# A change to a kernel

A Trainium2 kernel in Tile. Each change is traced through the code before it is run; then its result is given, and at the end why.

## The inputs

From the reference program:

~~~python
D_MODEL = 1024
BATCH = 1
SEQ = 512
DEPTH = 1
DEC_BATCH = 8
DEC_SEQ = 4
PAST_LEN = 4096
PAGE_SIZE = 128
SSD_INNER = D_MODEL
SSD_HEAD_DIM = 64
SSD_HEADS = SSD_INNER // SSD_HEAD_DIM
SSD_GROUPS = 2
SSD_STATE = 64
SSD_CONV = 4
SSD_CONV_CH = SSD_INNER + 2 * SSD_GROUPS * SSD_STATE
MLSTM_INNER = D_MODEL
MLSTM_HEADS = 4
MLSTM_HEAD_DIM = MLSTM_INNER // MLSTM_HEADS
CHUNK = 128
D_FF = ((8 * D_MODEL // 3 + 255) // 256) * 256
FFN_CONV = 3
IN_SPLITS = (SSD_INNER, SSD_CONV_CH, SSD_HEADS, MLSTM_INNER, MLSTM_INNER, MLSTM_INNER,
             2 * MLSTM_HEADS, MLSTM_INNER, 2 * D_MODEL)
N_IN = SSD_INNER + SSD_CONV_CH + SSD_HEADS + 4 * MLSTM_INNER + 2 * MLSTM_HEADS + 2 * D_MODEL
ALPHA = (2 * DEPTH) ** 0.25
BETA = (8 * DEPTH) ** -0.25
EPS = 1e-5
kernel_name = "hybrid_ssd_mlstm_convffn_step"
_first_inputs = setup_inputs
_narrow_inputs = setup_inputs
~~~

The reference program's inputs, by name, type and shape:

~~~text
x_prompt: float32 [1, 512, 1024]
x_sample: float32 [8, 4, 1024]
state_ssd: float32 [1, 8, 16, 64, 64]
state_ssd_conv: float32 [1, 8, 3, 1280]
state_mlstm_c: float32 [1, 8, 4, 256, 256]
state_mlstm_n: float32 [1, 8, 4, 256]
state_mlstm_m: float32 [1, 8, 4]
state_ffn_conv: float32 [1, 8, 2, 5632]
w_in: float32 [1, 1024, 8472]
ssd_conv_w: float32 [1, 4, 1280]
ssd_conv_b: float32 [1, 1280]
ssd_dt_bias: float32 [1, 16]
ssd_a_log: float32 [1, 16]
ssd_d: float32 [1, 16]
ssd_norm_w: float32 [1, 1024]
mlstm_gate_b: float32 [1, 8]
mlstm_norm_w: float32 [1, 1024]
w_branch_a: float32 [1, 1024, 1024]
w_branch_b: float32 [1, 1024, 1024]
w_out: float32 [1, 1024, 1024]
ln1_g: float32 [1, 1024]
ln1_b: float32 [1, 1024]
ffn_w_up: float32 [1, 1024, 5632]
ffn_conv_w: float32 [1, 3, 5632]
ffn_conv_b: float32 [1, 5632]
ffn_w_down: float32 [1, 2816, 1024]
ln2_g: float32 [1, 1024]
ln2_b: float32 [1, 1024]
~~~

## The kernel

This version passes the check below. Parts that the changes do not touch are left out, as marked.

~~~python
from contextlib import ExitStack, contextmanager
import concourse.bass as bass
import concourse.tile as tile
from concourse import mybir
from concourse._compat import with_exitstack
F32 = mybir.dt.float32
F32R = mybir.dt.float32r
BF16 = mybir.dt.bfloat16
AF = mybir.ActivationFunctionType
ALU = mybir.AluOpType
PSUM = bass.MemoryType.PSUM
T = 544
TP = 512
HF = ((0, 272), (272, 544))
NB = 8
DFF = 2816
NF = DFF // 128
ALPHA = 2.0 ** 0.25
EPS = 1e-5
BIG = 2.0 ** 100
_P = {}
_n = 0
# ... lines 23 to 29 left out
NPRM = _n
_C = {}
# ... lines 32 to 39 left out
NCON = _n
@with_exitstack
def hybrid_step(ctx: ExitStack, tc: tile.TileContext, h):
    nc = tc.nc
    V, S, G, PE = nc.vector, nc.scalar, nc.gpsimd, nc.tensor
    con = ctx.enter_context(tc.tile_pool(name="con", bufs=1))
    wp = ctx.enter_context(tc.tile_pool(name="wp", bufs=2))
    kt = ctx.enter_context(tc.tile_pool(name="kt", bufs=1))
    pmm = ctx.enter_context(tc.tile_pool(name="pmm", bufs=4, space=PSUM))
    pms = ctx.enter_context(tc.tile_pool(name="pms", bufs=4, space=PSUM))
    def xt(name, dt=F32R):
        return kt.tile([128, T], dt, tag="x", name=name, bufs=16)
    def yt(shape, name, dt=F32):
        return kt.tile(shape, dt, tag="y", name=name, bufs=32)
    def qt(shape, name, dt=F32):
        return kt.tile(shape, dt, tag="q", name=name, bufs=12)
    def mm_ps(name="mm"):
        return pmm.tile([128, 512], F32, tag="mm", name=name)
    def ps(name="ps"):
        return pms.tile([128, 512], F32, tag="ps", name=name)
    def split(hi, lo, src, scale=None):
        if scale is None:
            S.copy(hi, src)
            V.tensor_sub(lo, src, hi.bitcast(F32))
        else:
            S.activation(hi, src, AF.Copy, scale=scale)
            V.scalar_tensor_tensor(lo, src, scale, hi.bitcast(F32), ALU.mult, ALU.subtract)
    def w_tiles():
        raw = wp.tile([128, 1024], F32, tag="raw", name="wraw", bufs=3)
        wh = wp.tile([128, 1024], F32R, tag="wh", name="wh", bufs=2)
        wl = wp.tile([128, 1024], F32R, tag="wl", name="wl", bufs=2)
        return raw, wh, wl
    side = []
    def aside(pieces, rate=1):
        side.append((pieces, rate))
    def load_w(src, n=1024, share=False):
        with tc.high_priority(offset=1000000):
            out = load_w_(src, n, share)
        for _ in range(side[0][1] if side else 0):
            if next(side[0][0], None) is None:
                side.pop(0)
                break
        return out
    def flush():
        while side:
            for _ in side.pop(0)[0]:
                pass
    @contextmanager
    def behind_weights():
        with tc.issue_after(last_split[0].ins), tc.issue_after(last_split[1].ins):
            yield
    last_split = [None, None]
    def load_w_(src, n, share):
        raw, wh, wl = w_tiles()
        nc.sync.dma_start(out=raw[:, :n], in_=src)
        last_split[0] = S.copy(wh[:, :n], raw[:, :n])
        m = 768 if share else n
        last_split[1] = V.tensor_sub(wl[:, :m], raw[:, :m], wh[:, :m].bitcast(F32))
        if m < n:
            G.tensor_sub(wl[:, m:n], raw[:, m:n], wh[:, m:n].bitcast(F32))
        return wh, wl
    def gemm_k(psl, w0, w1, x, first, last, halves=(0, 1)):
        xh, xl = x
        for p, hf in zip(psl, halves):
            a, b = HF[hf]
            PE.matmul(p[:, :272], w0, xh[:, a:b], start=first, stop=False)
            PE.matmul(p[:, :272], w0, xl[:, a:b], start=False, stop=False)
        for p, hf in zip(psl, halves):
            a, b = HF[hf]
            PE.matmul(p[:, :272], w1, xh[:, a:b], start=False, stop=last)
    def gemm(srcs, X, halves=(0, 1), share=False, bank=None):
        if not isinstance(srcs, list):
            srcs = [(srcs, 8)]
        psl = [(bank or mm_ps)() for _ in halves]
        kk = 0
        for src, nk in srcs:
            wh, wl = load_w(src, nk * 128, share)
            for k in range(nk):
                c = slice(k * 128, k * 128 + 128)
                gemm_k(psl, wh[:, c], wl[:, c], X[kk], kk == 0, kk == len(X) - 1, halves)
                kk += 1
        return psl
    epsc = con.tile([128, 4], F32, name="epsc")
    V.memset(epsc[:, 0:1], EPS)
    V.memset(epsc[:, 1:2], -0.5)
    V.memset(epsc[:, 2:3], 4 * EPS)
    warm = yt([128, 128], "warm", BF16)
    V.memset(warm, 1.0)
    S.copy(epsc[:, 3:4], epsc[:, 0:1])
    pwarm = ps("pwarm")
    for i in range(32):
        PE.matmul(pwarm[:, 0:128], warm, warm, start=True, stop=True)
    X = []
    psf = [[mm_ps(), mm_ps()] for _ in range(2)] + [[ps(), ps()] for _ in range(2)]
    prm = con.tile([128, NPRM], F32, name="prm")
    cst = con.tile([128, NCON], F32, name="cst")
    for k2 in range(4):
        raw, wh, wl = w_tiles()
        for k in (2 * k2, 2 * k2 + 1):
            c = slice((k % 2) * 512, (k % 2) * 512 + 512)
            xr = yt([128, T], "xraw")
            nc.sync.dma_start(out=xr, in_=h["xT"][k])
            nc.scalar.dma_start(out=raw[:, c], in_=h["w0"][k])
            X.append((xt("xh"), xt("xl")))
            S.copy(X[k][0], xr)
            if k == 0:
                V.tensor_copy(wh[:, c], raw[:, c])
            V.tensor_sub(X[k][1], xr, X[k][0].bitcast(F32))
            if k == 0:
                V.tensor_sub(wl[:, c], raw[:, c], wh[:, c].bitcast(F32))
            else:
                split(wh[:, c], wl[:, c], raw[:, c])
            for w, part in ((wh, 0), (wh, 1), (wl, 0)):
# ... lines 153 to 161 left out
    def P(name, i=None, n=1):
        a, b = _P[name]
        return prm[:, a:b] if i is None else prm[:, a + i : a + i + n]
    def C(name):
        a, b = _C[name]
        return cst[:, a:b]
    ident = C("ident")
    sela = con.tile([128, 16], F32R, name="sela")
    V.tensor_copy(sela, C("sela"))
    selw = con.tile([128, 4], F32R, name="selw")
    V.tensor_copy(selw, C("selm"))
    selm = con.tile([128, 4], F32R, name="selm")
    V.tensor_scalar(selm, C("selm"), -1.0, None, ALU.mult)
    identb = con.tile([128, 128], BF16, name="identb")
    V.tensor_copy(identb, ident)
    mneg32 = con.tile([128, 16, 32], BF16, name="mneg32")
    V.memset(mneg32, 0.0)
    V.tensor_scalar(
        mneg32[0:32], C("tri32")[0:32].unsqueeze(1).to_broadcast([32, 16, 32]), BIG, -BIG,
        ALU.mult, ALU.add,
    )
    w1 = h["w1"]
    OFF = dict(z=0, xs=8, q=15, k=23, v=31, o=39, ga=47, gb=55)
    mixp = ExitStack()
    big = mixp.enter_context(tc.tile_pool(name="big", bufs=1))
    work = mixp.enter_context(tc.tile_pool(name="work", bufs=1))
    def w2(shape, name, dt=F32):
        return work.tile(shape, dt, tag="w2", name=name, bufs=5)
    def w4(shape, name, dt=F32):
        return work.tile(shape, dt, tag="w4", name=name, bufs=3)
    def vmt(shape, name, dt=F32):
        return work.tile(shape, dt, tag="vm", name=name, bufs=1)
    def tiny(shape, name, dt=F32):
        return work.tile(shape, dt, tag="tiny", name=name, bufs=6)
    tm = big.tile([128, 5, 128], F32, name="tm")
    mHL = big.tile([128, T], F32R, name="mHL")
    wHL = big.tile([128, T], F32R, name="wHL")
    wcb = big.tile([128, 4, 12], F32, name="wcb")
    wse = big.tile([32, 4], F32, name="wse")
    dend = big.tile([32, 16], F32, name="dend")
    mo = big.tile([36, 9], F32, name="mo")
    smp = big.tile([128, 24, 32], F32, name="smp")
    def hl(dst, src, a):
        n = a.stop - a.start
        G.memset(dst.bitcast(F32), 0.0)
        S.copy(dst[0:n], src[a])
        (V if a.start else G).tensor_sub(dst[32 : 32 + n], src[a], dst[0:n].bitcast(F32))
    R = slice(32, 36)
    def row(n, name):
        return qt([n, T], name)
    rmask = row(36, "rmask")
    nc.scalar.dma_start(out=rmask, in_=h["rmask"])
    u = row(68, "u")
    for p, (a, b) in zip(psf[0], HF):
        V.tensor_scalar(
            u[:, a:b], p[0:68, :272], P("rb")[0:68], C("sgn")[0:68], ALU.add, ALU.mult
        )
    ea, w_, lw, z0 = (row(36, n) for n in ("ea", "w_", "lw", "z0"))
    G.memset(z0, 0.0)
    V.scalar_tensor_tensor(ea, u[0:36], -1.0, u[0:36], ALU.mult, ALU.max)
    S.preload_act_table_set("natural_log_exp_and_others")
    S.activation(ea, ea, AF.Exp, scale=-1.0)
    V.tensor_scalar(w_, ea, 1.0, None, ALU.add)
    S.activation(lw, w_, AF.Ln)
    V.scalar_tensor_tensor(w_, w_, -1.0, ea, ALU.add, ALU.subtract)
    V.tensor_scalar(ea, ea, -0.5, 1.0, ALU.mult, ALU.add)
    V.tensor_mul(w_, w_, ea)
    V.scalar_tensor_tensor(w_, u[0:36], 0.0, w_, ALU.max, ALU.subtract)
    sp = lw
    V.tensor_add(sp, w_, lw)
    rt = row(128, "rt")
    G.memset(rt, 0.0)
    V.tensor_copy(rt[0:16], sp[0:16])
# ... lines 235 to 237 left out
    V.tensor_scalar(dtar[0:16], sp[0:16], arow, -1.0, ALU.mult, ALU.mult)
    acs = row(16, "acs")
    V.tensor_tensor_scan(acs, rmask[0:16], dtar[0:16], 0.0, ALU.mult, ALU.add)
    ecs = row(16, "ecs")
    S.activation(ecs, acs, AF.Exp)
    V.tensor_copy(rt[64:80], acs)
    aHL = qt([128, 288], "aHL", F32R)
    G.memset(aHL.bitcast(F32), 0.0)
    ah = qt([16, T], "ah", F32R)
    S.copy(ah, acs)
    for r in range(2):
        o = aHL[:, 0:256].rearrange("p (c t) -> p c t", c=4)
        hi, fu = (
            x[:, 0:512].rearrange("p (c r t) -> p c r t", c=4, r=2)[:, :, r] for x in (ah.bitcast(F32), acs)
        )
        G.tensor_copy(o[64 * r : 64 * r + 16], hi)
        G.tensor_sub(o[64 * r + 32 : 64 * r + 48], fu, hi)
    G.tensor_copy(aHL[0:16, 256:288], ah[:, 512:544].bitcast(F32))
    G.tensor_sub(aHL[32:48, 256:288], acs[:, 512:544], ah[:, 512:544].bitcast(F32))
    aS = aHL[:, 256:288]
    eHL = qt([128, T], "eHL", F32R)
    hl(eHL, ecs, slice(0, 16))
    lf, bcu, gr = ea, w_, u
    V.tensor_scalar(lf[R], sp[R], -1.0, None, ALU.mult)
    V.tensor_tensor_scan(bcu[R], rmask[R], lf[R], 0.0, ALU.mult, ALU.add)
    V.tensor_copy(gr[R], u[64:68])
    V.tensor_sub(gr[R], gr[R], bcu[R])
    V.tensor_copy(rt[R], gr[R])
# ... lines 266 to 269 left out
    mrow, mt, mp, wi = lw, ea, w_, z0
    V.tensor_tensor_scan(mrow[R], z0[R], gr[R], 0.0, ALU.add, ALU.max)
    hl(mHL, mrow, R)
    V.tensor_add(mt[R], bcu[R], mrow[R])
    V.tensor_scalar(mp[R, 0:128], mrow[R, 0:128], -1.0, None, ALU.mult)
    V.tensor_sub(
        mp[R, 128:512].rearrange("p (c t) -> p c t", c=3),
        mt[R, 127:511:128].unsqueeze(2).to_broadcast([4, 3, 128]),
        mrow[R, 128:512].rearrange("p (c t) -> p c t", c=3),
    )
    V.tensor_sub(
        mp[R, 512:544].rearrange("p (c t) -> p c t", c=8),
        m0.unsqueeze(2).to_broadcast([4, 8, 4]),
        mrow[R, 512:544].rearrange("p (c t) -> p c t", c=8),
    )
    S.activation(wi[R], mp[R], AF.Exp)
    hl(wHL, wi, R)
    S.activation(rt[96:100], mt[R], AF.Exp, scale=-1.0)
    V.tensor_copy(mo[R, 0:1], mt[R, 511:512])
# ... lines 289 to 316 left out
    xs = [yt([128, T], "xs") for _ in range(8)]
    def conv(j, psl):
        raw = yt([128, 571], "craw")
        G.memset(raw[:, 0:3], 0.0)
        rs_ = raw[:, 515:571].rearrange("p (b i) -> p b i", b=8)
        G.tensor_copy(rs_[:, :, 0:3], hist[:, j])
        with tc.high_priority(offset=1000000):
# ... lines 324 to 337 left out
        dst = bt if j == 8 else ct if j == 9 else xs[j]
# ... lines 339 to 364 left out
    V.tensor_copy(dend, pt[0:32, 128 : 128 + 16])
    nc.gpsimd.dma_start(out=h["o_sconv"], in_=cvo)
    gps = (slice(0, 64), slice(64, 128))
    SM = slice(512, 544)
    btok = yt([128, 4, 128], "btok")
    pb = ps("pb")
    for c in range(4):
        PE.transpose(pb[:, c * 128 : c * 128 + 128], bt[:, c * 128 : c * 128 + 128], ident)
    S.copy(btok, pb.rearrange("p (c n) -> p c n", c=4))
    cbm = yt([128, 2, 4, 64], "cbm")
    for g in range(2):
        pb = ps("pb")
        for c in range(4):
            for r in range(2):
                tk = slice(c * 128 + r * 64, c * 128 + r * 64 + 64)
                PE.matmul(
                    pb[gps[r], c * 64 : c * 64 + 64], bt[gps[g], tk], ct[gps[g], tk], start=True, stop=True
                )
        V.tensor_mul(
            cbm[:, g], pb[:, 0:256].rearrange("p (c n) -> p c n", c=4),
            C("triq").unsqueeze(1).to_broadcast([128, 4, 64]),
        )
    def ssd_pair(j):
        px = ps("px")
        for c in range(4):
            PE.transpose(px[:, c * 128 : c * 128 + 128], xs[j][:, c * 128 : c * 128 + 128], ident)
        xdt = w2([128, 4, 2, 64], "xdt")
        V.tensor_mul(
            xdt, px.rearrange("p (c i e) -> p c i e", c=4, i=2),
            tm[:, 0:4, j:16:8].unsqueeze(3).to_broadcast([128, 4, 2, 64]),
        )
        sel = yt([128, 3, 2, 64], "sel", F32R)
        S.copy(
            sel, C("selb")[:, 6 * j : 6 * j + 6].rearrange("p (z m) -> p z m", z=3).unsqueeze(3).to_broadcast(
                [128, 3, 2, 64])
        )
        sel = sel.rearrange("p z m e -> p z (m e)")
        pl = ps("pl")
        p4 = pl.rearrange("p (i c t) -> p i c t", i=2, c=4)
        for i in range(2):
            PE.matmul(
                pl[:, 256 * i : 256 * i + 256], sel[:, i], aHL[:, 0:256], start=True, stop=True
            )
        ld = yt([128, 2, 4, 64], "ld")
        for i in range(2):
            asum = tm[:, 0:4, 64 + 8 * i + j : 65 + 8 * i + j].to_broadcast([128, 4, 64])
            V.tensor_tensor(ld[:, i], p4[:, i], asum, ALU.min)
            V.tensor_sub(ld[:, i], ld[:, i], asum)
        S.activation(ld, ld, AF.Exp)
        xdw = w2([128, 4, 2, 64], "xdw")
        for i in range(2):
            G.tensor_mul(xdw[:, :, i], xdt[:, :, i], ld[:, i, :, 63:64].to_broadcast([128, 4, 64]))
        V.tensor_mul(ld, ld, cbm)
        pe_ = ps("pe")
        PE.matmul(pe_, sel[:, 2], eHL[:, 0:512], start=True, stop=True)
        ch = yt([128, 512], "ch")
        V.tensor_mul(ch[:, 64:512], pe_[:, 64:512], ct[:, 64:512])
        cd = tiny([128, 8], "cd")
        V.tensor_copy(cd, pe_[:, 63:512:64])
        pst = [ps("pst") for _ in range(2)]
        for c in range(4):
            for r in range(2):
                for i in range(2):
                    PE.matmul(
                        pst[r][gps[i], c * 64 : c * 64 + 64], btok[gps[r], c, gps[i]], xdw[gps[r], c, i],
                        start=True, stop=True,
                    )
        hv = w2([128, 8, 64], "hv")
        V.tensor_copy(hv[:, 0], pst[0][:, 0:64])
        for k in range(1, 8):
            o = (k // 2) * 64
            V.scalar_tensor_tensor(
                hv[:, k], hv[:, k - 1], cd[:, k : k + 1], pst[k % 2][:, o : o + 64], ALU.mult, ALU.add
            )
        nc.gpsimd.dma_start(out=h["o_hp"][:, j], in_=hv[:, 7])
        py = [ps("py") for _ in range(2)]
        for c in range(4):
            for r in range(2):
                for i in range(2):
                    PE.matmul(
                        py[r][gps[i], c * 64 : c * 64 + 64], xdt[gps[r], c, i], ld[gps[r], i, c],
                        start=True, stop=True,
                    )
        po = ps("po")
        for k in range(1, 8):
            tk = slice(k * 64, k * 64 + 64)
            for i in range(2):
                PE.matmul(po[gps[i], tk], hv[gps[i], k - 1], ch[gps[i], tk], start=True, stop=True)
        x4 = xs[j][:, 0:512].rearrange("p (c r t) -> p c r t", c=4, r=2)
        for r in range(2):
            V.scalar_tensor_tensor(
                x4[:, :, r], x4[:, :, r], P("dd", j), py[r][:, 0:256].rearrange("p (c t) -> p c t", c=4),
                ALU.mult, ALU.add,
            )
        V.tensor_add(xs[j][:, 64:512], xs[j][:, 64:512], po[:, 64:512])
    for j in range(8):
        ssd_pair(j)
    def ssd_samples():
        h0 = []
        for b in range(8):
            t_ = yt([128, 8, 64], "h0")
            nc.sync.dma_start(out=t_, in_=h["h0"][b])
            h0.append(t_)
        btk = tiny([32, 128], "btk")
        pb0, pb1 = ps("pb0"), ps("pb1")
        PE.transpose(pb0[0:32, 0:128], bt[:, SM], ident)
        for g in range(2):
            PE.matmul((pb0, pb1)[g][0:32, 128:160], bt[gps[g], SM], ct[gps[g], SM], start=True, stop=True)
        S.copy(btk, pb0[0:32, 0:128])
        cb_ = tiny([32, 2, 32], "cbs")
        for g in range(2):
            V.tensor_mul(cb_[:, g], (pb0, pb1)[g][0:32, 128:160], C("tri32")[0:32])
        xdt = w4([32, 8, 2, 64], "xdts")
        for q in range(2):
            px = ps("px")
            for j in range(4):
                PE.transpose(px[0:32, j * 128 : j * 128 + 128], xs[4 * q + j][:, SM], ident)
            for i in range(2):
                V.tensor_mul(
                    xdt[:, 4 * q : 4 * q + 4, i],
                    px[0:32].rearrange("p (j i e) -> p j i e", j=4, i=2)[:, :, i],
                    tm[0:32, 4, 8 * i + 4 * q : 8 * i + 4 * q + 4].unsqueeze(2).to_broadcast([32, 4, 64]),
                )
        acm = yt([128, 16, 32], "acm", F32R)
        V.tensor_mul(
            acm, aS.bitcast(F32).unsqueeze(1).to_broadcast([128, 16, 32]),
            sela.bitcast(F32).unsqueeze(2).to_broadcast([128, 16, 32]),
        )
        sd = yt([128, 16, 32], "sd", F32R)
        V.tensor_scalar(
            sd, sela.bitcast(F32).unsqueeze(2).to_broadcast([128, 16, 32]), -1.0, None, ALU.mult
        )
        on = yt([128, 128], "on", F32R)
# ... lines 498 to 502 left out
        p3 = pl.rearrange("p (h t) -> p h t", h=16)
        PE.matmul(p3, on, acm, start=True, stop=False)
        PE.matmul(p3, am, sd, start=False, stop=False)
        PE.matmul(p3, identb, mneg32, start=False, stop=True)
        ld = yt([32, 16, 32], "lds")
        S.activation(ld, p3[0:32], AF.Exp)
        for g in range(2):
            V.tensor_mul(
                ld[:, 8 * g : 8 * g + 8], ld[:, 8 * g : 8 * g + 8],
                cb_[:, g].unsqueeze(1).to_broadcast([32, 8, 32]),
            )
        xw = w4([128, 2, 8, 64], "xw", F32R)
        for i in range(2):
            t_ = yt([32, 8, 64], "xdws")
            V.tensor_mul(
                t_, xdt[:, :, i], dend[:, 8 * i : 8 * i + 8].unsqueeze(2).to_broadcast([32, 8, 64])
            )
            S.copy(xw[0:32, i], t_)
            S.copy(xw[32:64, i], t_)
            V.tensor_sub(xw[64:96, i], t_, xw[0:32, i].bitcast(F32))
            V.tensor_sub(xw[96:128, i], t_, xw[0:32, i].bitcast(F32))
        bst = tiny([128, 128], "bst", F32R)
        S.copy(bst[0:32], btk)
        S.copy(bst[64:96], btk)
        V.tensor_sub(bst[32:64], btk, bst[0:32].bitcast(F32))
        V.tensor_sub(bst[96:128], btk, bst[0:32].bitcast(F32))
        btm = {}
        for g in range(2):
            for q in range(2):
                t_ = yt([128, 4, 128], "btm", F32R)
                G.memset(t_[:, :, gps[1 - g]].bitcast(F32), 0.0)
                V.tensor_mul(
                    t_[:, :, gps[g]], bst[:, gps[g]].bitcast(F32).unsqueeze(1).to_broadcast([128, 4, 64]),
                    C("bm")[:, 4 * q : 4 * q + 4].unsqueeze(2).to_broadcast([128, 4, 64]),
                )
                btm[g, q] = t_
        cs = [tiny([128, 32], "cs", F32R) for _ in range(2)]
        split(cs[0], cs[1], ct[:, SM])
        cm = []
        for q in range(2):
            t_ = yt([128, 4, 128], "cm", F32R)
            G.memset(t_.bitcast(F32), 0.0)
            for part in range(2):
                for g in range(2):
                    o = 64 * part + 32 * g
                    V.tensor_mul(
                        t_[gps[g], :, o : o + 32],
                        cs[part][gps[g]].bitcast(F32).unsqueeze(1).to_broadcast([64, 4, 32]),
                        C("bmq")[gps[g], 128 * q : 128 * q + 128].rearrange("p (b t) -> p b t", b=4),
                    )
            cm.append(t_)
        eg = tiny([16, 2, 2, 32], "eg")
        V.tensor_mul(
            eg, ecs[:, SM].unsqueeze(1).unsqueeze(1).to_broadcast([16, 2, 2, 32]),
            C("g2")[0:16].unsqueeze(1).unsqueeze(3).to_broadcast([16, 2, 2, 32]),
        )
        ee = tiny([16, 8, 8], "ee")
        V.tensor_mul(
            ee, ecs[:, 515:544:4].unsqueeze(1).to_broadcast([16, 8, 8]),
            C("m8")[0:16].unsqueeze(2).to_broadcast([16, 8, 8]),
        )
        pe_ = ps("pe")
        PE.matmul(pe_[:, 0:8], eg.rearrange("p a g t -> p (a g t)"), C("m8")[0:16], start=True, stop=True)
        PE.matmul(
            pe_[:, 8:72].rearrange("p (k b) -> p k b", k=8), C("selg")[0:16], ee, start=True, stop=True
        )
        cd = tiny([128, 72], "cds")
        V.tensor_copy(cd, pe_[:, 0:72])
        cde = cd[:, 8:72].rearrange("p (k b) -> p k b", k=8)
        po = ps("po")
        for b in range(8):
            hh_, hl_ = yt([128, 512], "hh", F32R), yt([128, 512], "hl", F32R)
            f = h0[b].rearrange("p k e -> p (k e)")
            split(hh_, hl_, f)
            for m_, st in ((hh_, b == 0), (hl_, False)):
                PE.matmul(po, cm[b // 4][:, b % 4], m_, start=st, stop=b == 7 and not st and m_ is hl_)
            pst = ps("pst")
            for g in range(2):
                PE.matmul(
                    pst, btm[g, b // 4][:, b % 4], xw[:, g].rearrange("p k e -> p (k e)"),
                    start=g == 0, stop=g == 1,
                )
            G.tensor_mul(h0[b], h0[b], cde[:, :, b : b + 1].to_broadcast([128, 8, 64]))
            V.tensor_add(f, f, pst)
            nc.gpsimd.dma_start(out=h["o_hs"][b], in_=h0[b])
        yo = yt([128, 8, 64], "yo")
        V.tensor_mul(
            yo, po.rearrange("p (k e) -> p k e", k=8), cd[:, 0:8].unsqueeze(2).to_broadcast([128, 8, 64])
        )
        py = ps("py")
        rg = C("rg").rearrange("p (g t) -> p g t", g=2)
        for j in range(8):
            for i in range(2):
                o = py[gps[i], j * 32 : j * 32 + 32]
                PE.matmul(o, xdt[:, j, i], ld[:, 8 * i + j], start=j == 0, stop=False)
        for j in range(8):
            for i in range(2):
                o = py[gps[i], j * 32 : j * 32 + 32]
                PE.matmul(o, yo[:, j], rg[:, i], start=False, stop=j == 7)
        for j in range(8):
            V.scalar_tensor_tensor(
                xs[j][:, SM], xs[j][:, SM], P("dd", j), py[:, j * 32 : j * 32 + 32], ALU.mult, ALU.add
            )
    ssd_samples()
    def qkv_head(hd):
        out = []
        for s in range(3):
            for d in range(2):
                j = 2 * hd + d
                psl = gemm(w1[OFF["qkv"[s]] + j], X)
                t_ = qt([128, T], "qkv"[s])
                for p, (a, b) in zip(psl, HF):
                    S.copy(t_[:, a:b], p[:, :272])
                G.tensor_copy(smp[:, 8 * s + j], t_[:, SM])
                out.append(t_)
        return out[0:2], out[2:4], out[4:6]
    heads = [qkv_head(hd) for hd in range(2)]
    sq = yt([128, T], "sqsum")
    Y = []
    for j in range(8):
        psl = gemm(w1[OFF["z"] + j], X)
        tz = yt([128, T], "tz")
        for p, (a, b) in zip(psl, HF):
            S.activation(tz[:, a:b], p[:, :272], AF.Tanh, scale=0.5)
            V.scalar_tensor_tensor(tz[:, a:b], tz[:, a:b], 1.0, p[:, :272], ALU.add, ALU.mult)
        V.tensor_mul(xs[j], xs[j], tz)
        if j == 0:
            S.activation(sq, xs[j], AF.Square)
        else:
            s2 = yt([128, T], "sq2")
            S.activation(s2, xs[j], AF.Square)
            G.tensor_add(sq, sq, s2)
        yh, yl = yt([128, T], "yh", F32R), yt([128, T], "yl", F32R)
        split(yh, yl, xs[j], scale=P("nw", j))
        Y.append((yh, yl))
    rsa = big.tile([128, T], F32, name="rsa")
    for i, (a, b) in enumerate(HF):
        pq = ps("pq")
        PE.matmul(pq[:, :272], C("mean"), sq[:, a:b], start=True, stop=True)
        S.activation(rsa[:, a:b], pq[:, :272], AF.Ln, bias=epsc[:, 2:3])
    S.activation(rsa, rsa, AF.Exp, scale=-0.5)
    hmt = []
    def o_gate(js):
        for j in js:
            psl = gemm(w1[OFF["o"] + j], X)
            t_ = yt([128, T], "hmt")
            for p, (a, b) in zip(psl, HF):
                S.activation(t_[:, a:b], p[:, :272], AF.Tanh, scale=0.5)
            V.tensor_scalar(t_, t_, 1.0, P("mw", j), ALU.add, ALU.mult)
            hmt.append(t_)
# ... lines 653 to 734 left out
        def product(p, terms):
            for i, ((ah, al), (bh, bl)) in enumerate(terms):
                last = i == len(terms) - 1
                PE.matmul(p, ah, bh, start=i == 0, stop=False)
                PE.matmul(p, ah, bl, start=False, stop=False)
                PE.matmul(p, al, bh, start=False, stop=last)
# ... lines 741 to 904 left out
    def branch_a(j):
        pg = gemm(w1[OFF["ga"] + j], X)
        t_ = yt([128, T], "av")
        for p, (a, b) in zip(pg, HF):
            S.activation(t_[:, a:b], p[:, :272], AF.Tanh, scale=0.5)
        V.scalar_tensor_tensor(t_, t_, 1.0, rsa, ALU.add, ALU.mult)
        pa = gemm(h["wa"][j], Y)
        for p, (a, b) in zip(pa, HF):
            V.tensor_mul(t_[:, a:b], t_[:, a:b], p[:, :272])
        av.append(t_)
    aside(mlstm_head(0, *heads[0]), 2)
    o_gate(range(6))
    flush()
    for hd in (1, 2):
        aside(mlstm_head(hd, *heads[hd]), 2)
        heads.append(qkv_head(hd + 1))
        flush()
    aside(mlstm_head(3, *heads[3]), 3)
    aside(mlstm_samples(), 2)
    o_gate(range(6, 8))
    for j in range(8):
        branch_a(j)
    gb = []
    def gate_b(j):
        pg = gemm(w1[OFF["gb"] + j], X)
        t_ = qt([128, T], "gb")
        for p, (a, b) in zip(pg, HF):
            ins = S.activation(t_[:, a:b], p[:, :272], AF.Tanh, scale=0.5)
        gb.append(t_)
        return ins
    gate_b(0)
    gate_b(1)
    gate_b(2)
    flush()
    H = []
    for j in range(8):
        hh, hl_ = yt([128, T], "hh", F32R), yt([128, T], "hl", F32R)
        split(hh, hl_, hmt[j], scale=0.5)
        H.append((hh, hl_))
    M = []
    for j in range(8):
        if j < 5:
            last_tanh = gate_b(j + 3)
        if j == 1:
            xres = [qt([128, T], "xres") for _ in range(8)]
            for k in range(8):
                nc.gpsimd.dma_start(out=xres[k], in_=h["xT"][k])
        t_ = gb[j]
        pb = gemm(h["wb"][j], H)
        for p, (a, b) in zip(pb, HF):
            V.scalar_tensor_tensor(t_[:, a:b], t_[:, a:b], 1.0, p[:, :272], ALU.add, ALU.mult)
        V.tensor_add(t_, t_, av[j])
        mh, ml = yt([128, T], "mh", F32R), yt([128, T], "ml", F32R)
        split(mh, ml, t_, scale=0.5)
# ... lines 959 to 961 left out
    fp = ffn.enter_context(tc.tile_pool(name="fp", bufs=1))
    def ft(shape, name):
        return fp.tile(shape, F32, tag="fw", name=name, bufs=12)
    def lt(name, bufs):
        return fp.tile([128, 272], F32, tag=name, name=name, bufs=bufs)
    table = "natural_log_exp_and_others"
    class Norm:
        def __init__(self, r, hf, emit, sums, n):
            self.n = n
            self.r, self.hf, self.emit = r, hf, emit
            self.split = emit is emit1
            self.sum, self.sq = (t[:, slice(*HF[hf])] for t in sums)
        def before(self, k):
            if k >= self.n:
                V.scalar_tensor_tensor(self.r[k], self.r[k], ALPHA, self.neg, ALU.mult, ALU.add)
        def tile(self, k, p):
            if k < self.n:
                V.scalar_tensor_tensor(self.r[k], self.r[k], ALPHA, p, ALU.mult, ALU.add)
                if k == 0:
                    G.tensor_copy(self.sum, self.r[0])
                else:
                    G.tensor_add(self.sum, self.sum, self.r[k])
                if k == self.n - 1:
                    self.centre()
            else:
                V.tensor_add(self.r[k], self.r[k], p)
                self.late(k)
        def centre(self):
            c = ps("pcen")[:, :272]
            PE.matmul(c, C("ones"), self.sum, start=True, stop=True)
            self.neg = self.sum
            V.tensor_scalar(self.neg, c, -1.0 / (128 * self.n), None, ALU.mult)
            for k in range(self.n):
                V.tensor_add(self.r[k], self.r[k], self.neg)
                s = self.sq if k == 0 else lt("lsq", 2)
                S.activation(s, self.r[k], AF.Square)
                if k:
                    G.tensor_add(self.sq, self.sq, s)
        def late(self, k):
            s = lt("lsq", 2)
            S.activation(s, self.r[k], AF.Square)
            if k == self.n:
                self.dl, self.va = ps("pdel")[:, :272], ps("pvar")[:, :272]
            PE.matmul(self.dl, C("mean"), self.r[k], start=k == self.n, stop=k == 7)
            if k < 7:
                G.tensor_add(self.sq, self.sq, s)
            else:
                PE.matmul(self.va, C("mean"), self.sq, start=True, stop=False)
                PE.matmul(self.va, C("mean"), s, start=False, stop=True)
# ... lines 1011 to 1029 left out
        def finish_aside(self, n):
            def pieces():
                it = self.finish(n)
                while True:
                    with behind_weights():
                        if next(it, None) is None:
                            return
                    yield 1
            aside(pieces())
        def finish_now(self):
            for _ in self.finish(8):
                pass
    JW, JD = 1, 7
    X1 = [(xt("x1h"), xt("x1l")) for _ in range(8)]
    def emit1(k, hf, x, rs):
        b = P("b1", k)
        V.scalar_tensor_tensor(x, x, P("g1", k), rs, ALU.mult, ALU.mult)
        hi, lo = (t[:, slice(*HF[hf])] for t in X1[k])
        S.activation(hi, x, AF.Identity, bias=b)
        V.scalar_tensor_tensor(lo, x, b, hi.bitcast(F32), ALU.add, ALU.subtract)
    def in_order(product, ln, n):
        for j in range(n):
            product(ln, j)
        for j in range(n, 8):
            product(ln[:1], j)
        ln[0].finish_aside(2 if n < 3 else 4)
        for j in range(n, 8):
            product(ln[1:], j)
        flush()
    def wo(lns, j):
        for ln in lns:
            ln.before(j)
        psl = gemm(h["wo"][j], M, [ln.hf for ln in lns], len(lns) == 1)
        for ln, p in zip(lns, psl):
            ln.tile(j, p[:, :272])
# ... lines 1065 to 1069 left out
    fh = fp.tile([128, 44, 8, 2], F32, name="fh")
    nc.gpsimd.dma_start(out=fh, in_=h["fconv"])
    fo = fp.tile([128, 44, 18], F32, name="fo")
    def up_raw(j):
        raw = ft([128, 562], "fraw")
        G.memset(raw[:, 0:2], 0.0)
        G.tensor_copy(raw[:, 514:562].rearrange("p (b i) -> p b i", b=8)[:, :, 0:2], fh[:, j])
        return raw
    def up_a(raw, p):
        S.copy(raw[:, 2:274], p[:, :272])
    def up_b(raw, p, j):
        rs_ = raw[:, 514:562].rearrange("p (b i) -> p b i", b=8)
        S.copy(raw[:, 274:514], p[:, :240])
        S.copy(rs_[:, :, 2:6], p[:, 240:272].rearrange("p (b i) -> p b i", b=8))
        G.tensor_copy(fo[:, j, 0:2], raw[:, 512:514])
        G.tensor_copy(fo[:, j, 2:18].rearrange("p (b i) -> p b i", b=8), rs_[:, :, 4:6])
# ... lines 1086 to 1089 left out
        for t in range(1, 3):
            V.scalar_tensor_tensor(
                acc[:, 0:560], raw[:, t : t + 560], P("fw", 3 * j + t), acc[:, 0:560], ALU.mult, ALU.add
            )
        return acc
    HS = []
    def up_out(gate, val):
        ins = S.activation(gate[:, 0:560], gate[:, 0:560], AF.Silu)
        hp = ft([128, T], "hp")
        V.tensor_mul(hp[:, 0:512], gate[:, 0:512], val[:, 0:512])
        sv = [x[:, 514:562].rearrange("p (b i) -> p b i", b=8)[:, :, 0:4] for x in (gate, val)]
        V.tensor_mul(hp[:, 512:544].rearrange("p (b i) -> p b i", b=8), sv[0], sv[1])
        new = qt if len(HS) < 6 else yt
        hi, lo = new([128, T], "fh_", F32R), new([128, T], "fl_", F32R)
        split(hi, lo, hp)
        HS.append((hi, lo))
        return ins
    NA = 3
    raws = {}
    ln[1].finish_aside(2)
    for f in range(NA):
        for j in (f, f + NF):
            raws[j] = up_raw(j)
            up_a(raws[j], gemm(h["wu"][j], X1, (0,), True)[0])
    flush()
    for f in range(NF):
        accs = []
        for j in (f, f + NF):
            if f < NA:
                accs.append(up_b(raws[j], gemm(h["wu"][j], X1, (1,), True)[0], j))
            else:
                psl = gemm(h["wu"][j], X1)
                raw = up_raw(j)
                up_a(raw, psl[0])
                accs.append(up_b(raw, psl[1], j))
        last_silu = up_out(*accs)
    nc.gpsimd.dma_start(out=h["o_fconv"], in_=fo)
    r2 = [[ft([128, 2, 272], "r2") for _ in range(4)] for _ in range(2)]
    def emit2(k, hf, x, rs):
        g, b = P("g2", k), P("b2", k)
        if k < 6:
            V.scalar_tensor_tensor(x, x, g, rs, ALU.mult, ALU.mult)
            S.activation(x, x, AF.Identity, bias=b)
        else:
            G.tensor_mul(x, x, rs)
            V.tensor_scalar(x, x, g, b, ALU.mult, ALU.add)
        if k % 2:
            nc.sync.dma_start(out=h["o_y"][hf, k // 2], in_=r2[hf][k // 2])
    def down(lns, j):
        srcs = [(h["wd"][j, :, 0:1024], 8), (h["wd"][j, :, 1024:2048], 8), (h["wd"][j, :, 2048:2816], 6)]
        for ln in lns:
            x = [t[:, slice(*HF[ln.hf])].bitcast(F32) for t in X1[j]]
            G.tensor_add(ln.r[j], x[0], x[1])
            ln.before(j)
        psl = gemm(srcs, HS, [ln.hf for ln in lns], len(lns) == 1)
        for ln, p in zip(lns, psl):
            ln.tile(j, p[:, :272])
# ... lines 1147 to 1156 left out
    def put(name, a):
        lo, hi = _C[name]
        a = np.asarray(a, np.float32)
        assert a.shape[1] == hi - lo, name
        c[: a.shape[0], lo:hi] = a
# ... lines 1162 to 1187 left out
_OUTS = {
# ... lines 1189 to 1191 left out
def kernel(**inputs):
# ... lines 1193 to 1198 left out
    def blocks(w):
        K, N = w.shape
        return np.ascontiguousarray(
            w.reshape(K // 128, 128, N // 128, 128).transpose(2, 1, 0, 3).reshape(N // 128, 128, K)
        )
    def chan(v):
        return v.reshape(-1, 128).T
# ... lines 1206 to 1218 left out
    w0 = np.concatenate([small, xbc[:, 1024:], xbc[:, :128]], 1)
# ... lines 1220 to 1227 left out
    def put(name, val):
        lo, hi = _P[name]
        prm[: val.shape[0], lo:hi] = val
# ... lines 1231 to 1268 left out
    for name, arr in d.items():
        arrays[f"in_{name}"] = arr
        hd[name] = nc.dram_tensor(f"in_{name}", arr.shape, F32, kind="ExternalInput").ap()
    for name, shape in _OUTS.items():
        hd[name] = nc.dram_tensor(f"out_{name}", shape, F32, kind="ExternalOutput").ap()
# ... lines 1274 to 1297 left out
~~~

## The check

Each version is built for the chip and then run in the instruction-level simulator with its race detector on. The run must end, and the outputs must be finite and agree with the reference within bounds. A version can fail by a data race, a semaphore race, a deadlock, NaN or inf, wrong values, a read of memory that it has not written, or a refusal by the build. The simulator fills memory that was never written with NaN and refuses most reads of bytes that still belong to an earlier tile. Tile gives a tile its slot at its first write; tiles of one tag take their slots in the order in which the code first writes them, while other ready work may be reordered; a deadlock over slots is found when the kernel is built.

## Change 1, to the kernel above

~~~diff
--- before.py
+++ after.py
@@ -50,7 +50,7 @@
     def xt(name, dt=F32R):
         return kt.tile([128, T], dt, tag="x", name=name, bufs=16)
     def yt(shape, name, dt=F32):
-        return kt.tile(shape, dt, tag="y", name=name, bufs=32)
+        return kt.tile(shape, dt, tag="y", name=name, bufs=31)
     def qt(shape, name, dt=F32):
         return kt.tile(shape, dt, tag="q", name=name, bufs=12)
     def mm_ps(name="mm"):
@@ -98,26 +98,28 @@
         if m < n:
             G.tensor_sub(wl[:, m:n], raw[:, m:n], wh[:, m:n].bitcast(F32))
         return wh, wl
-    def gemm_k(psl, w0, w1, x, first, last, halves=(0, 1)):
-        xh, xl = x
+    def gemm_k(psl, w, xs, first, last, halves):
         for p, hf in zip(psl, halves):
             a, b = HF[hf]
-            PE.matmul(p[:, :272], w0, xh[:, a:b], start=first, stop=False)
-            PE.matmul(p[:, :272], w0, xl[:, a:b], start=False, stop=False)
-        for p, hf in zip(psl, halves):
-            a, b = HF[hf]
-            PE.matmul(p[:, :272], w1, xh[:, a:b], start=False, stop=last)
+            for i, x in enumerate(xs):
+                PE.matmul(
+                    p[:, :272], w, x[:, a:b], start=first and i == 0, stop=last and i == len(xs) - 1
+                )
     def gemm(srcs, X, halves=(0, 1), share=False, bank=None):
         if not isinstance(srcs, list):
             srcs = [(srcs, 8)]
         psl = [(bank or mm_ps)() for _ in halves]
-        kk = 0
+        k0 = 0
         for src, nk in srcs:
             wh, wl = load_w(src, nk * 128, share)
-            for k in range(nk):
-                c = slice(k * 128, k * 128 + 128)
-                gemm_k(psl, wh[:, c], wl[:, c], X[kk], kk == 0, kk == len(X) - 1, halves)
-                kk += 1
+            for w, low in ((wh, False), (wl, True)):
+                for k in range(nk):
+                    xh, xl = X[k0 + k]
+                    gemm_k(
+                        psl, w[:, k * 128 : k * 128 + 128], (xh,) if low else (xh, xl),
+                        k0 + k == 0 and not low, k0 + k == len(X) - 1 and low, halves,
+                    )
+            k0 += nk
         return psl
     epsc = con.tile([128, 4], F32, name="epsc")
     V.memset(epsc[:, 0:1], EPS)
@@ -196,16 +198,18 @@
     tm = big.tile([128, 5, 128], F32, name="tm")
     mHL = big.tile([128, T], F32R, name="mHL")
     wHL = big.tile([128, T], F32R, name="wHL")
+    aHL = big.tile([128, 288], F32R, name="aHL")
+    eHL = big.tile([128, TP], F32R, name="eHL")
     wcb = big.tile([128, 4, 12], F32, name="wcb")
     wse = big.tile([32, 4], F32, name="wse")
     dend = big.tile([32, 16], F32, name="dend")
     mo = big.tile([36, 9], F32, name="mo")
     smp = big.tile([128, 24, 32], F32, name="smp")
-    def hl(dst, src, a):
+    def hl(dst, src, a, m=T):
         n = a.stop - a.start
         G.memset(dst.bitcast(F32), 0.0)
-        S.copy(dst[0:n], src[a])
-        (V if a.start else G).tensor_sub(dst[32 : 32 + n], src[a], dst[0:n].bitcast(F32))
+        S.copy(dst[0:n], src[a, 0:m])
+        (V if a.start else G).tensor_sub(dst[32 : 32 + n], src[a, 0:m], dst[0:n].bitcast(F32))
     R = slice(32, 36)
     def row(n, name):
         return qt([n, T], name)
@@ -241,9 +245,8 @@
     ecs = row(16, "ecs")
     S.activation(ecs, acs, AF.Exp)
     V.tensor_copy(rt[64:80], acs)
-    aHL = qt([128, 288], "aHL", F32R)
     G.memset(aHL.bitcast(F32), 0.0)
-    ah = qt([16, T], "ah", F32R)
+    ah = row(16, "ah").bitcast(F32R)
     S.copy(ah, acs)
     for r in range(2):
         o = aHL[:, 0:256].rearrange("p (c t) -> p c t", c=4)
@@ -255,8 +258,9 @@
     G.tensor_copy(aHL[0:16, 256:288], ah[:, 512:544].bitcast(F32))
     G.tensor_sub(aHL[32:48, 256:288], acs[:, 512:544], ah[:, 512:544].bitcast(F32))
     aS = aHL[:, 256:288]
-    eHL = qt([128, T], "eHL", F32R)
-    hl(eHL, ecs, slice(0, 16))
+    hl(eHL, ecs, slice(0, 16), TP)
+    ecS = big.tile([16, 32], F32, name="ecS")
+    G.tensor_copy(ecS, ecs[:, 512:544])
     lf, bcu, gr = ea, w_, u
     V.tensor_scalar(lf[R], sp[R], -1.0, None, ALU.mult)
     V.tensor_tensor_scan(bcu[R], rmask[R], lf[R], 0.0, ALU.mult, ALU.add)
@@ -384,7 +388,8 @@
             cbm[:, g], pb[:, 0:256].rearrange("p (c n) -> p c n", c=4),
             C("triq").unsqueeze(1).to_broadcast([128, 4, 64]),
         )
-    def ssd_pair(j):
+    pairs = {}
+    def ssd_a(j):
         px = ps("px")
         for c in range(4):
             PE.transpose(px[:, c * 128 : c * 128 + 128], xs[j][:, c * 128 : c * 128 + 128], ident)
@@ -405,6 +410,8 @@
             PE.matmul(
                 pl[:, 256 * i : 256 * i + 256], sel[:, i], aHL[:, 0:256], start=True, stop=True
             )
+        pe_ = ps("pe")
+        PE.matmul(pe_, sel[:, 2], eHL, start=True, stop=True)
         ld = yt([128, 2, 4, 64], "ld")
         for i in range(2):
             asum = tm[:, 0:4, 64 + 8 * i + j : 65 + 8 * i + j].to_broadcast([128, 4, 64])
@@ -415,12 +422,13 @@
         for i in range(2):
             G.tensor_mul(xdw[:, :, i], xdt[:, :, i], ld[:, i, :, 63:64].to_broadcast([128, 4, 64]))
         V.tensor_mul(ld, ld, cbm)
-        pe_ = ps("pe")
-        PE.matmul(pe_, sel[:, 2], eHL[:, 0:512], start=True, stop=True)
         ch = yt([128, 512], "ch")
         V.tensor_mul(ch[:, 64:512], pe_[:, 64:512], ct[:, 64:512])
         cd = tiny([128, 8], "cd")
         V.tensor_copy(cd, pe_[:, 63:512:64])
+        pairs[j] = xdt, ld, xdw, ch, cd
+    def ssd_b(j):
+        xdt, ld, xdw, ch, cd = pairs[j]
         pst = [ps("pst") for _ in range(2)]
         for c in range(4):
             for r in range(2):
@@ -429,14 +437,6 @@
                         pst[r][gps[i], c * 64 : c * 64 + 64], btok[gps[r], c, gps[i]], xdw[gps[r], c, i],
                         start=True, stop=True,
                     )
-        hv = w2([128, 8, 64], "hv")
-        V.tensor_copy(hv[:, 0], pst[0][:, 0:64])
-        for k in range(1, 8):
-            o = (k // 2) * 64
-            V.scalar_tensor_tensor(
-                hv[:, k], hv[:, k - 1], cd[:, k : k + 1], pst[k % 2][:, o : o + 64], ALU.mult, ALU.add
-            )
-        nc.gpsimd.dma_start(out=h["o_hp"][:, j], in_=hv[:, 7])
         py = [ps("py") for _ in range(2)]
         for c in range(4):
             for r in range(2):
@@ -445,25 +445,43 @@
                         py[r][gps[i], c * 64 : c * 64 + 64], xdt[gps[r], c, i], ld[gps[r], i, c],
                         start=True, stop=True,
                     )
-        po = ps("po")
+        hv = yt([128, 8, 64], "hv")
+        V.tensor_copy(hv[:, 0], pst[0][:, 0:64])
         for k in range(1, 8):
-            tk = slice(k * 64, k * 64 + 64)
-            for i in range(2):
-                PE.matmul(po[gps[i], tk], hv[gps[i], k - 1], ch[gps[i], tk], start=True, stop=True)
+            o = (k // 2) * 64
+            V.scalar_tensor_tensor(
+                hv[:, k], hv[:, k - 1], cd[:, k : k + 1], pst[k % 2][:, o : o + 64], ALU.mult, ALU.add
+            )
+        nc.gpsimd.dma_start(out=h["o_hp"][:, j], in_=hv[:, 7])
         x4 = xs[j][:, 0:512].rearrange("p (c r t) -> p c r t", c=4, r=2)
         for r in range(2):
             V.scalar_tensor_tensor(
                 x4[:, :, r], x4[:, :, r], P("dd", j), py[r][:, 0:256].rearrange("p (c t) -> p c t", c=4),
                 ALU.mult, ALU.add,
             )
+        pairs[j] = hv, ch
+    def ssd_c(j):
+        hv, ch = pairs.pop(j)
+        po = ps("po")
+        for k in range(1, 8):
+            tk = slice(k * 64, k * 64 + 64)
+            for i in range(2):
+                PE.matmul(po[gps[i], tk], hv[gps[i], k - 1], ch[gps[i], tk], start=True, stop=True)
         V.tensor_add(xs[j][:, 64:512], xs[j][:, 64:512], po[:, 64:512])
-    for j in range(8):
-        ssd_pair(j)
+    def ssd_pairs():
+        for j in range(10):
+            if j > 1:
+                ssd_c(j - 2)
+            if j < 8:
+                ssd_a(j)
+            if 0 < j < 9:
+                ssd_b(j - 1)
+            yield 1
     def ssd_samples():
         h0 = []
-        for b in range(8):
+        def load():
             t_ = yt([128, 8, 64], "h0")
-            nc.sync.dma_start(out=t_, in_=h["h0"][b])
+            nc.gpsimd.dma_start(out=t_, in_=h["h0"][len(h0)])
             h0.append(t_)
         btk = tiny([32, 128], "btk")
         pb0, pb1 = ps("pb0"), ps("pb1")
@@ -485,6 +503,7 @@
                     px[0:32].rearrange("p (j i e) -> p j i e", j=4, i=2)[:, :, i],
                     tm[0:32, 4, 8 * i + 4 * q : 8 * i + 4 * q + 4].unsqueeze(2).to_broadcast([32, 4, 64]),
                 )
+        yield 1
         acm = yt([128, 16, 32], "acm", F32R)
         V.tensor_mul(
             acm, aS.bitcast(F32).unsqueeze(1).to_broadcast([128, 16, 32]),
@@ -511,6 +530,7 @@
                 ld[:, 8 * g : 8 * g + 8], ld[:, 8 * g : 8 * g + 8],
                 cb_[:, g].unsqueeze(1).to_broadcast([32, 8, 32]),
             )
+        yield 1
         xw = w4([128, 2, 8, 64], "xw", F32R)
         for i in range(2):
             t_ = yt([32, 8, 64], "xdws")
@@ -521,6 +541,7 @@
             S.copy(xw[32:64, i], t_)
             V.tensor_sub(xw[64:96, i], t_, xw[0:32, i].bitcast(F32))
             V.tensor_sub(xw[96:128, i], t_, xw[0:32, i].bitcast(F32))
+        yield 1
         bst = tiny([128, 128], "bst", F32R)
         S.copy(bst[0:32], btk)
         S.copy(bst[64:96], btk)
@@ -536,6 +557,9 @@
                     C("bm")[:, 4 * q : 4 * q + 4].unsqueeze(2).to_broadcast([128, 4, 64]),
                 )
                 btm[g, q] = t_
+        load()
+        load()
+        yield 1
         cs = [tiny([128, 32], "cs", F32R) for _ in range(2)]
         split(cs[0], cs[1], ct[:, SM])
         cm = []
@@ -553,12 +577,12 @@
             cm.append(t_)
         eg = tiny([16, 2, 2, 32], "eg")
         V.tensor_mul(
-            eg, ecs[:, SM].unsqueeze(1).unsqueeze(1).to_broadcast([16, 2, 2, 32]),
+            eg, ecS.unsqueeze(1).unsqueeze(1).to_broadcast([16, 2, 2, 32]),
             C("g2")[0:16].unsqueeze(1).unsqueeze(3).to_broadcast([16, 2, 2, 32]),
         )
         ee = tiny([16, 8, 8], "ee")
         V.tensor_mul(
-            ee, ecs[:, 515:544:4].unsqueeze(1).to_broadcast([16, 8, 8]),
+            ee, ecS[:, 3:32:4].unsqueeze(1).to_broadcast([16, 8, 8]),
             C("m8")[0:16].unsqueeze(2).to_broadcast([16, 8, 8]),
         )
         pe_ = ps("pe")
@@ -569,8 +593,12 @@
         cd = tiny([128, 72], "cds")
         V.tensor_copy(cd, pe_[:, 0:72])
         cde = cd[:, 8:72].rearrange("p (k b) -> p k b", k=8)
+        load()
+        yield 1
         po = ps("po")
         for b in range(8):
+            if len(h0) < 8:
+                load()
             hh_, hl_ = yt([128, 512], "hh", F32R), yt([128, 512], "hl", F32R)
             f = h0[b].rearrange("p k e -> p (k e)")
             split(hh_, hl_, f)
@@ -585,6 +613,7 @@
             G.tensor_mul(h0[b], h0[b], cde[:, :, b : b + 1].to_broadcast([128, 8, 64]))
             V.tensor_add(f, f, pst)
             nc.gpsimd.dma_start(out=h["o_hs"][b], in_=h0[b])
+            yield 1
         yo = yt([128, 8, 64], "yo")
         V.tensor_mul(
             yo, po.rearrange("p (k e) -> p k e", k=8), cd[:, 0:8].unsqueeze(2).to_broadcast([128, 8, 64])
@@ -603,7 +632,6 @@
             V.scalar_tensor_tensor(
                 xs[j][:, SM], xs[j][:, SM], P("dd", j), py[:, j * 32 : j * 32 + 32], ALU.mult, ALU.add
             )
-    ssd_samples()
     def qkv_head(hd):
         out = []
         for s in range(3):
@@ -616,7 +644,10 @@
                 G.tensor_copy(smp[:, 8 * s + j], t_[:, SM])
                 out.append(t_)
         return out[0:2], out[2:4], out[4:6]
+    aside(ssd_pairs(), 1)
+    aside(ssd_samples(), 3)
     heads = [qkv_head(hd) for hd in range(2)]
+    flush()
     sq = yt([128, T], "sqsum")
     Y = []
     for j in range(8):
@@ -938,7 +969,8 @@
     flush()
     H = []
     for j in range(8):
-        hh, hl_ = yt([128, T], "hh", F32R), yt([128, T], "hl", F32R)
+        new = w4 if j == 7 else yt
+        hh, hl_ = new([128, T], "hh", F32R), new([128, T], "hl", F32R)
         split(hh, hl_, hmt[j], scale=0.5)
         H.append((hh, hl_))
     M = []
~~~

### Trace

1. The hunks, in order.
 - Tag "y" drops from 32 to 31 slots.
 - `gemm_k` and `gemm` run all high-weight products of a source, then all low ones (tag "mm" by default).
 - `aHL`, `eHL` (now 512 wide) and `ecS` go to pool `big`; `hl` takes a width `m`.
 - `ah` becomes `row(16, "ah").bitcast(F32R)`.
 - `ecS` copies `ecs[:, 512:544]`.
 - `ssd_pair` splits into `ssd_a`, `ssd_b` and `ssd_c` with dict `pairs`; `hv` moves from "w2" to "y"; `pe_` comes earlier.
 - `ssd_pairs` and `ssd_samples` become generators; `h0` loads come one at a time on the gpsimd queue.
 - `eg` and `ee` read `ecS`.
 - Both generators go aside during two `qkv_head` calls, then `flush()`.
 - `H[7]` uses tag "w4".

2. Flags of `gemm`. For eight blocks, `start` needs `k0 + k == 0`, high weights and `i == 0`: one matmul per half. `stop` needs `k0 + k == 7` and low weights, with `xs = (xh,)`. Middle trip k=3, high: xh and xl, both flags false. In `down`, sources of 8, 8 and 6 give k0 = 0, 8, 16, and 16+5 = 21 = `len(X) - 1` only on the last low pass. Each half has its own bank, so one half's start cannot clear the other's written bits, which the Trainium skill (PSUM) says are cleared per bank. The product set hh, hl, lh is unchanged.

3. `hl(eHL, ecs, slice(0, 16), TP)`: dst rows 0:16 and 32:48 are 512 wide and src is `[16, 512]`. The other calls keep m=544 against 544-wide `mHL` and `wHL`. The memset covers all of `eHL`. The matmul into `pe_` is 512 columns, one bank. `ah` is the same bytes as before, written by `S.copy` as F32R and read back as F32; no matmul reads it.

4. Who writes `ecS`? `G.tensor_copy(ecS, ecs[:, 512:544])` follows the Exp into `ecs`. Old columns 515, 519, ..., 543 are new columns 3, 7, ..., 31: `3:32:4` has eight entries. Both operands are in SBUF, legal for GpSimd.

5. Trips of `ssd_pairs`. j=0: a(0). j=1: a(1), b(0). j=2: c(0), a(2), b(1). j=8: c(6), b(7). j=9: c(7). `pairs[j]` holds five items when b unpacks them and two when c pops them. `ssd_b` puts `dd*x + py` into `xs[j]` before c adds `po`; the transposes in a came earlier. The arithmetic stays.

6. Can the "ps" tag, four banks, jam? Middle trip j=3: po, px, pl, pe_, pst0, pst1, py0, py1. `po` is freed by the add, `px` by `xdt`, `pl` by `ld`, `pe_` by `ch` and `cd`. None of these needs a later bank. Then pst and py take four together; pst is freed by `hv`, py by the `x4` ops. In samples, `po` holds one bank over eight pieces while `pst` rotates over three. The `gemm` around them uses "mm" only. This holds.

7. "w2": xdt and xdw of two adjacent pairs are four of five slots. "tiny": cd of two pairs; in samples cs, cs, eg, ee, cds are five once bst's readers end, of six. No cycle.

8. Aside counts. Two heads give 12 `load_w` calls. Calls 1 to 10 take the ten pair pieces, call 11 meets the end and pops, call 12 starts samples, and `flush()` runs the rest. So `xs[j]` is complete before the z loop. Twelve "q" tiles live in `heads` equal the 12 slots; `aHL`, `eHL` and the sample columns of `ecs` no longer need "q" there, which is why they moved. Hidden lines of samples may name others; not guessed.

9. `h0`: loads 0, 1, then 2, then at b=0 number 3, up to b=4 number 7. `h0[b]` always exists when read. Tile semaphores order each DMA. Visible "y" use there: xs 8, bt, ct, lds, btm 4, cm 2, h0 4, hh/hl up to 4, about 25 of 31.

10. "y" at the M loop. At j=6, with all of H in "y", H 16 + av 1 + M 14 = 31. With `H[7]` in "w4", 14 + av 1 + M 14 = 29. A "w4" slot holds at least `xw`'s 4096 bytes, and 2176 fits. Its last reader is the wb[7] product inside the loop. Whether the pool closes earlier is in the hidden lines 959 to 961, which follow it.

11. "y" at the end of `branch_a`: Y 16, hmt 8, av 8 make 32, against 31. Does `av[7]` block for ever? Its first write is the Tanh from `pg`. The wa[7] products read Y and write `pa`, and do not read `av[7]`. Banks: pg 2 and pa 2 fill the four of "mm", the earlier pair being freed by multiplies into `av[6]`, which had slot 31 (16 + 8 + 7). The weight split for wa[7] has high priority and needs no "y". So those products can be placed before the Tanh; they retire Y tiles and `av[7]` gets a slot. This rests on ready work passing a tile that waits for its slot, which the statement of the check allows.

12. The margin at `av[6]` is nil: 31 of 31. A "y" tile of `mlstm_head` or `mlstm_samples` held over that moment would close a cycle if its release needs `av[6]` or work behind it, because wa[7] needs banks behind it. Those lines are left out. The printed lines show none.

13. Space: `big` grows by 1152 + 2048 + 128 = 3328 bytes; "y" gives back at least `craw`'s 571 × 4 = 2284. Net growth is near 1 KiB. NPRM, NCON and the hidden tiles prevent a total.

14. Weighing: order, values, banks and operands close. The riskiest access is the first write of `av[7]` with 32 tiles wanting 31 slots; the wa[7] products, free of `av[7]`, close it. A slot deadlock through hidden "y" tiles is the remaining risk, then a space refusal. The forecast is that it passes.

Verdict before the run: it passes the check (chance of passing: 66 in 100).

### Result

The version deadlocked.

~~~text
DeadlockException: Deadlock detected!
Tile fl__12130 (needed by I-12132, InstTensorTensor from kernel.py::63) is waiting for a slot of tag 'y' of pool 'kt' (bufs=31); all of that tag's slots are held by fh__10113, fh__10257, fh__10401, fh__10545, fh__10689, fh__10833, fh__10977, fh__11121, fh__11265, fh__11409, fh__11553, fh__11697, fh__11841, fh__11985, fh__12129, fh__9969, fl__10114, fl__10258, fl__10402, fl__10546, fl__10690, fl__10834, fl__10978, fl__11122, fl__11266, fl__11410, fl__11554, fl__11698, fl__11842, fl__11986, fl__9970.
Tile wh_12466 (needed by I-12469, InstTensorCopy from kernel.py::95) is waiting for a slot of tag 'wh' (without tag= or offset=, a tile's tag is its name) of pool 'wp' (bufs=2); all of that tag's slots are held by wh_12258, wh_12416.
Tile wraw_12623 (needed by I-12626, InstDMACopy from kernel.py::94) is waiting for a slot of tag 'raw' of pool 'wp' (bufs=3); all of that tag's slots are held by wraw_12465, wraw_12519, wraw_12573.
If the tiles on a line above must be live at the same time, raise bufs= for their tag or give some of them another tag.
  line 1306, in kernel: with _tile.TileContext(nc, schedule_with_timeline_sim=True) as tc:
~~~

## Trying a fix

The message says that `fl__12130` waits for a slot of tag "y", and that all 31 are held by 16 `fh_` and 15 `fl_` tiles. `up_out` makes one pair per trip of `for f in range(NF)`, 22 pairs. `new = qt if len(HS) < 6 else yt` puts 6 pairs into the 12 slots of "q"; the other 16 pairs need 32 slots of "y". Every `down` product reads all of `HS`, so none is released before the last low part is written. The waits for `wh_12466` and `wraw_12623` follow from that. The change to `bufs=31` set it off; it moved `H[7]` to "w4" but left this second full set. One tile needs another home for the whole of `down`. Tag "fw" has 12 slots of which `r2` takes 8, so the saved "y" slot stays saved.

~~~diff
--- before.py
+++ after.py
@@ -993,6 +993,6 @@
     ffn = ExitStack()
     fp = ffn.enter_context(tc.tile_pool(name="fp", bufs=1))
-    def ft(shape, name):
-        return fp.tile(shape, F32, tag="fw", name=name, bufs=12)
+    def ft(shape, name, dt=F32):
+        return fp.tile(shape, dt, tag="fw", name=name, bufs=12)
     def lt(name, bufs):
         return fp.tile([128, 272], F32, tag=name, name=name, bufs=bufs)
@@ -1133,5 +1133,6 @@
         V.tensor_mul(hp[:, 512:544].rearrange("p (b i) -> p b i", b=8), sv[0], sv[1])
         new = qt if len(HS) < 6 else yt
-        hi, lo = new([128, T], "fh_", F32R), new([128, T], "fl_", F32R)
+        low = ft if len(HS) == NF - 1 else new
+        hi, lo = new([128, T], "fh_", F32R), low([128, T], "fl_", F32R)
         split(hi, lo, hp)
         HS.append((hi, lo))
~~~

Tag "y" then holds 15 pairs and the last high part, 31 of 31. The last low part takes an "fw" slot; with the eight `r2` tiles that is 9 of 12, and the raw and product tiles before them are released without `down`. Its 2176 bytes fit beside `fraw`'s 2248, so no space is added. Left-out users of "fw", or a race or wrong value that the deadlock hid, remain the risks; a pass is likelier. Chance of passing: 82 in 100.

The patched version passed the check.

The run confirms that 31 "y" slots hold the rest of `HS` and that "fw" has room for the last low part. It says nothing of how near "fw" is to full; the try's reliance on unprinted users of that tag was a guess. The patch cures the fault for the check and keeps the whole change; it gives up one "fw" slot during `down`. Raising `bufs` back to 32 would also give these tiles their slot, but it takes back the space that the change saved, and it was not run with the larger `big` pool. The patched version was not run on a chip.

## Why change 1 failed

The rule that decides the case is that a tile waits for a free slot of its tag; it comes from the message and from the statement of the check. When every slot of the tag is held by a tile whose release needs a reader that itself needs the waiting tile, none of them comes free. Before the change `bufs=32` protected these lines: it fitted the 32 FFN tiles of "y" exactly, with no slot to spare.

On a chip. The build stops while the instructions are being ordered, so no program exists and nothing reaches a chip.

The trace in hindsight. No step visited `up_out`. Step 1 recorded "Tag "y" drops from 32 to 31 slots", but steps 9 to 12 recounted "y" only for the samples, the M loop and `branch_a`. The FFN half of the kernel, where no hunk touches the placement of `HS`, was left uncounted. `new = qt if len(HS) < 6 else yt`, `NF = DFF // 128` and the two `new(...)` calls give 2 × (22 − 6) = 32 before any run. Step 2 even traced `down` with sources of 8, 8 and 6 blocks, which shows that all 22 pairs are live together.

Step 14 placed the remaining slot risk in "hidden "y" tiles", while printed lines decided the case. It also named the first write of `av[7]` as the riskiest access. Step 11 had asked whether 32 tiles against 31 would block there. The message shows no block at that place: the scheduling had reached the last `lo` of the FFN. That fits the step's reasoning, and the patched version keeps the same demand there and passes.

To carry over. When a change lowers `bufs` of a shared tag, count the live tiles at every place in the kernel that draws on the tag, unedited phases included. A list kept whole for a later product, such as `HS`, must fit entirely, because its last tile is needed before its first can be released.
